# A change to a kernel

A Trainium2 kernel in raw Bass. Each change is traced through the code before it is run; then its result is given, and at the end why.

## The inputs

From the reference program:

~~~python
D_MODEL = 1024
BATCH = 1
SEQ = 256
DEPTH = 2
N_META = 16
BLK = 128
PAD = BLK - N_META
ROPE_THETA = 10000.0
EPS = 1e-6
NEG = -1e30
FOX_HEADS = 8
FOX_DH = 64
MLA_HEADS = 8
MLA_NOPE = 64
MLA_ROPE = 32
MLA_V = 64
MLA_QLORA = 384
MLA_KVLORA = 256
SWA_HEADS = 8
SWA_KV_HEADS = 2
SWA_DH = 64
WINDOW = 128
BRANCH_W = 512
N_BRANCH = 3
SPLIT_SIZES = (
    FOX_HEADS * FOX_DH, FOX_HEADS * FOX_DH, FOX_HEADS * FOX_DH, FOX_HEADS, BRANCH_W,
    MLA_QLORA, MLA_KVLORA, MLA_ROPE, BRANCH_W,
    SWA_HEADS * SWA_DH, SWA_KV_HEADS * SWA_DH, SWA_KV_HEADS * SWA_DH, BRANCH_W,
    N_BRANCH * D_MODEL,
)
N_IN = sum(SPLIT_SIZES)
MIX_W = D_MODEL // 4
N_BRANCH_2 = 4
CHUNK = 64
ROPE_BASE = 10000.0
CONV_K = 4
RET_HEADS = 4
RET_DK = MIX_W // RET_HEADS
RET_DV = MIX_W // RET_HEADS
SSD_HEADS = 4
SSD_P = MIX_W // SSD_HEADS
SSD_N = 128
SSD_GROUPS = 2
SSD_CONV_CH = MIX_W + 2 * SSD_GROUPS * SSD_N
GLA_HEADS = 4
GLA_DK = MIX_W // (2 * GLA_HEADS)
GLA_DV = MIX_W // GLA_HEADS
def setup_inputs(seed=0):
    out = dict(first_inputs(seed))
    for name, value in second_inputs(seed + 1).items():
        if name != "x":
            out[name + "_2"] = value
    return out
def setup_inputs(seed=0):
    import zlib
    import numpy as np
    out = dict(_drawn_inputs(seed))
    spreads = {}
    factors = {'norm_g': 3.106,
     'g_cq': 8.0,
     'g_ckv': 6.299,
     'sinks': 5.607,
     'ret_norm_g_2': 20.437,
     'ssd_conv_b_2': 3.099,
     'ssd_norm_g_2': 11.948,
     'gla_b_alpha_2': 3.5,
     'gla_norm_g_2': 21.0,
     'ml_conv_b_2': 7.532,
     'ml_b_i_2': 64.0,
     'ml_norm_g_2': 22.315,
     'final_norm_g_2': 7.742,
     'ffn_norm_g_2': 6.651}
    for name, (base, spread) in spreads.items():
        noise = np.random.default_rng([zlib.crc32(name.encode()), seed]).standard_normal(out[name].shape)
        drawn = base * np.exp(spread * noise) if base else spread * noise
        out[name] = jnp.asarray(drawn.astype(out[name].dtype))
    for name, factor in factors.items():
        out[name] = (out[name] * factor).astype(out[name].dtype)
    return out
~~~

## The kernel

This version passes the check below. Parts that the changes do not touch are left out, as marked.

~~~python
from contextlib import ExitStack
import numpy as np
import concourse.bass as bass
from concourse import mybir
F32 = mybir.dt.float32
F32R = mybir.dt.float32r
U32 = mybir.dt.uint32
ALU = mybir.AluOpType
ACT = mybir.ActivationFunctionType
AX = mybir.AxisListType
P = 128
D = 1024
KT = D // P
DEPTH = 2
META = 16
SEQ = 256
TA = META + SEQ
EPS = 1e-6
NEG = -1e30
THETA = 10000.0
SLOT = 2080
NSLOT = 4
NHIGH = 2
# ... lines 24 to 28 left out
EXPERTS = 8
# ... lines 30 to 35 left out
HALF = NF // 2
UPS = EXPERTS * HALF
TILES = 3 * UPS
def constants():
    f = np.float32
    cols, parts = {}, []
    def put(name, a):
        full = np.zeros((P, a.shape[1]), f)
        full[:a.shape[0]] = a
        at = sum(x.shape[1] for x in parts)
        cols[name] = (at, a.shape[1])
# ... lines 47 to 91 left out
def build(nc, a, consts, out, events):
    ccols, _, c_shared, c_first = constants()
    with ExitStack() as ctx:
        new = {}
        limit = nc.sbuf_bytes_remaining // 4 - 16
        n_low = (NSLOT + NHIGH) * SLOT + 2 * KT * TA
# ... lines 98 to 104 stand in the diff
            with nc.sbuf_tensor("memr_ring", [P, at_tail - at_ring], F32R) as memr_ring:
                pass
            with nc.sbuf_tensor("below_tail", [P, at_tail - at_ring], F32):
# ... lines 108 to 119 left out
        def carve(*shape):
            n = int(np.prod(shape))
            top[0] += n
            first = top[0] - n
            assert top[0] <= limit and (first >= n_low or top[0] <= n_low), (first, n, limit)
            if first < n_low:
                return shaped(mem_low[:, first:top[0]], shape)
            return shaped(mem_high[:, first - n_low:top[0] - n_low], shape)
        def carve_both(*shape):
            v = carve(*shape)
            lo = top[0] - int(np.prod(shape))
            if lo < n_low:
                return v, shaped(memr[:, lo:top[0]], shape)
            if lo >= at_tail:
                return shaped(mem_tail[:, lo - at_tail:top[0] - at_tail], shape), \
                    shaped(memr_tail[:, lo - at_tail:top[0] - at_tail], shape)
            return v, shaped(memr_ring[:, lo - at_ring:top[0] - at_ring], shape)
# ... lines 137 to 143 left out
        h, hl = carve_both(KT, TA)
        at_hh = top[0]
        hf, hh = high_places(KT, TA)
        assert top[0] == n_low
        x = carve(KT, TA)
# ... lines 149 to 155 stand in the diff
        asc = carve(4, TA)
        stat = carve(2, 16)
        mark = top[0] = -(-top[0] // 8) * 8
        def const(name, parts=P):
            at, n = ccols[name]
            if at < c_shared:
                return cs[0:parts, at:at + n]
            if at < c_first:
                return cs1[0:parts, at - c_shared:at - c_shared + n]
# ... lines 165 to 177 stand in the diff
        ptm = [carve(W2B) for _ in range(2)]
        ptx = [carve(TA) for _ in range(2)]
        assert top[0] <= at_sq + KT * TA
        late = asc.rearrange("p a b -> p (a b)")
# ... lines 182 to 226 left out
        raw, raw_r = map(list, zip(*[carve_both(2048) for _ in range(6)]))
# ... lines 228 to 258 left out
        banks = [ctx.enter_context(nc.psum_tensor(f"bank{i}", [P, 512], F32)) for i in range(8)]
        ACC = banks[0:2]
        SB = banks[2:4]
        TB = banks[4:6]
        XB = banks[6]
        OB = banks[7]
# ... lines 265 to 271 left out
        def sig(name, *key, by=1):
            s = family(name)
            counts[name] += by
            new[(name, *key)] = counts[name]
            value_of[0] = s, counts[name]
            return s, by
        def at(name, *key):
            return family(name), events.get((name, *key), 1)
# ... lines 280 to 286 left out
        tiles = []
# ... lines 288 to 292 left out
        def full(eng, *name):
            n = unit[name]
            eng.wait_ge(*at(f"acc_full{n % 2}", *name))
            return ACC[n % 2]
        def free(*name):
            n = unit[name]
            s = family(f"acc_free{n % 2}")
            value_of[0] = s, n // 2 + 1
            return s, 1
        def evacuated(*name):
            n = unit[name]
            return family(f"acc_free{n % 2}"), n // 2 + 1
        class Steps:
            def __init__(self, eng, own):
                self.eng, self.own, self.last = eng, own, None
            def __call__(self, ins, signal=None):
                s, by = signal or sig(self.own)
                ins.then_inc(s, by)
                self.last = value_of[0]
            def settle(self):
                if self.last:
                    self.eng.wait_ge(*self.last)
# ... lines 315 to 318 left out
        def pc(name, i=0, parts=P, at_=0):
            c, par_ = (pcol1[name][0] + i, par1) if name in pcol1 else (pcol2[name][0] + i, par2)
            return par_[at_:at_ + parts, c:c + 1]
# ... lines 322 to 345 left out
        n1, par1, pcol1 = len(param_dmas), par, pcol
        par, pcol = par2, pcol2
        vecs(layers("mix_g"), a["mix_norm_g_2"], 8)
        for nm in ("ret", "ssd", "gla", "ml"):
# ... lines 350 to 450 left out
        def mlp(pe, l):
# ... lines 452 to 462 left out
            for c, (f0, nf) in enumerate(STEPS):
                for f in range(nf):
                    F = f0 + f
# ... lines 466 to 471 left out
                    for m, k, i in order:
                        _, _, _, high, low = up_parts(F, m)
# ... lines 474 to 485 left out
        def transposes(pe, g):
# ... lines 487 to 493 left out
            for qt, (q0, nq) in enumerate(TT):
                if not q0 and c:
                    continue
                for kt in range(qt + 1):
                    k0, nk = TT[kt]
                    dst = (XB[0:nk, q0:q0 + nq], TB[g % 2][0:nk, q0 - META:q0 - META + nq],
# ... lines 500 to 519 left out
        def first_row(l):
            return META if l == DEPTH - 1 else 0
# ... lines 522 to 527 left out
        def down_tile(d):
            return 3 * d + 6 if d < UPS - 2 else TILES - UPS + d
# ... lines 530 to 659 left out
        def moe_act(act):
            A, cp = nc.scalar.activation, nc.scalar.copy
            for t in range(2):
                for c in range(2):
                    act.wait_ge(*at("htok_full", t, c))
                    cp(htok_h[:, t, 512 * c:512 * c + 512], YB[2 * t + c][:, :]).then_inc(*sig("htok_high", t, c))
            act.wait_ge(*at("top_diff"))
            A(route[:, 7, 0:2], route[:, 6, 0:2], ACT.Exp).then_inc(*sig("top_exp"))
            def high(p, n):
                act.wait_ge(family(f"m_raw{n % RAW}"), p * (16 * TILES // RAW) + 16 * (n // RAW + 1))
                act.wait_ge(*tile_done(p, n - HI))
                cp(hi_r[n % HI], raw[n % RAW]).then_inc(family("m_high"), 1)
# ... lines 672 to 675 left out
            def picked_out(p, e):
                for j in range(2):
                    act.wait_ge(family("m_picked"), p * 2 * EXPERTS + 2 * e + j + 1)
                    cp(picked[0:CAP, 512 * j:512 * j + 512], (XB, OB)[j][0:CAP, :]).then_inc(family("m_picked_out"), 1)
# ... lines 680 to 684 left out
            def y_high(p, e):
                act.wait_ge(*tile_done(p, down_tile(HALF * e + HALF - 1)))
                for j in range(2):
                    cp(ye_h[0:CAP, 512 * j:512 * j + 512], SB[j][0:CAP, :]).then_inc(family("m_y_high"), 1)
            def body(p):
                for s in range(UPS + 2):
# ... lines 691 to 693 left out
                    if s < UPS:
                        high(p, up_tile(s, 0))
                        if s == 0:
# ... lines 697 to 702 stand in the diff
                            .then_inc(family("m_tanh"), 1)
                    if c == 0 and e:
                        act.wait_ge(family("m_gt_full"), p * EXPERTS + e)
                        cp(gt_r[0:CAP, :], XB[0:CAP, 0:T]).then_inc(family("m_gt"), 1)
                    if c == 9 and e + 1 < EXPERTS:
                        picked_out(p, e + 1)
                    if c == 10 and e + 1 < EXPERTS:
                        expert_in(p, e + 1)
# ... lines 711 to 717 stand in the diff
            V = nc.vector
            S3, TS, TTn = V.scalar_tensor_tensor, V.tensor_scalar, V.tensor_tensor
# ... lines 720 to 747 left out
            for t in range(2):
                for c in range(2):
                    part = slice(512 * c, 512 * c + 512)
# ... lines 751 to 767 left out
            st(V.tensor_reduce(route[:, 15, 0:1], b[:, 0:8], AX.X, ALU.max), free("total"))
# ... lines 769 to 774 left out
            def low(p, n):
                dve.wait_ge(family("m_high"), p * TILES + n + 1)
                TTn(raw_r[n % RAW], raw[n % RAW], hi_f[n % HI], ALU.subtract).then_inc(family("m_split"), 1)
            def he_low(p, e, j):
# ... lines 779 to 781 left out
                TTn(he_l[e % 2][:, 4 * j:4 * j + 4, :], (XB, OB)[j][:, 0:4 * CAP].rearrange("p (k c) -> p k c", k=4),
                    he_f[e % 2][:, 4 * j:4 * j + 4, :], ALU.subtract).then_inc(family("m_he"), 1)
# ... lines 784 to 789 left out
            def y_low(p, e):
                for j in range(2):
                    part = slice(512 * j, 512 * j + 512)
                    dve.wait_ge(family("m_y_high"), p * 2 * EXPERTS + 2 * e + j + 1)
                    TTn(ye_l[0:CAP, part], SB[j][0:CAP, :], ye_f[0:CAP, part], ALU.subtract).then_inc(family("m_y_low"), 1)
            def add(p, e, r):
                dve.wait_ge(family("m_scattered"), p * 4 * EXPERTS + 4 * e + r + 1)
                v = x2[:, 2 * r:2 * r + 2, :]
                TTn(v, (XB, OB)[r % 2][:, :].rearrange("p (j c) -> p j c", j=2), v, ALU.add).then_inc(family("m_added"), 1)
            def body(p):
                place(p, 0)
                for s in range(UPS + 2):
# ... lines 802 to 804 left out
                    if s < UPS:
                        low(p, up_tile(s, 0))
                        if s == 0:
# ... lines 808 to 813 stand in the diff
                        S3(out=hid[2 + g % 2][0:CAP, 0:T], in0=hid[g % 2][0:CAP, 0:T], scalar=1.0,
                           in1=ACC[g % 2][0:CAP, 0:T], op0=ALU.add, op1=ALU.mult).then_inc(family("m_silu"), 1)
                        dve.wait_ge(family("m_silu"), p * UPS + g + 1)
                        S3(out=act_e[0:CAP, g % 2, :], in0=hid[2 + g % 2][0:CAP, 0:T],
                           scalar=slot_gate[0:CAP, g // HALF % 2:g // HALF % 2 + 1], in1=ACC[g % 2][0:CAP, T:2 * T], op0=ALU.mult, op1=ALU.mult).then_inc(family("m_hidden"), 1)
                    if s >= 2:
# ... lines 820 to 826 stand in the diff
                        place(p, e + 1)
                    if c == 10 and e + 1 < EXPERTS:
# ... lines 829 to 841 left out
        def _(pe):
            def open_group(name):
                n = unit[name] = len(unit)
                if n >= 2:
                    old = next(k for k, v in unit.items() if v == n - 2)
                    pe.wait_ge(*evacuated(*old))
                return ACC[n % 2]
            def gemm(name, mms, out, chunk=None):
                bank = open_group(name)
                key = fresh.pop() if fresh else None
                for i, (lhsT, rhs) in enumerate(mms):
                    if key is not None:
                        pe.wait_ge(*at("h_ready", key, i))
                    ins = pe.matmul(out(bank), lhsT, rhs, start=(i == 0), stop=(i == len(mms) - 1))
                ins.then_inc(*sig(f"acc_full{unit[name] % 2}", *name))
                if chunk is not None:
                    last_use[chunk] = (f"acc_full{unit[name] % 2}", *name)
# ... lines 859 to 863 left out
            def split_chunk(w, l, lo, hi):
                c = hi - lo
                return split_pieces(w[l][:, lo:hi], KT, c, (0, P, c) if c > P + 16 else (0, c))
            def split_pieces(src, kt, c, cuts):
# ... lines 868 to 871 left out
                high, low = hring_r[(len(splits) - 1) % NHIGH], wring_r[n % NSLOT]
                return n, first, *(v[:, 0:kt * c].rearrange("p (k c) -> p k c", k=kt) for v in (high, low))
            seen = [-1]
            def gemm3(name, ch, c0, m, operands, out, slots=tuple(range(KT)), key=None, src=(hh, hl)):
                n, first, high, low = ch
# ... lines 877 to 880 left out
                bank = open_group(name)
                key = fresh.pop() if fresh else key
                kinds = ((high, src[0], "h_high"), (high, src[1], "h_ready"), (low, src[0], None))
# ... lines 884 to 895 left out
                last_use[n] = event
                for i in range(first, tile + 1):
# ... lines 898 to 912 stand in the diff
                                w_, h_, event = kinds[i]
                                if event and name is names[0]:
                                    pe.wait_ge(*at(event, key, k))
                                ins = pe.matmul(bank[0:m, lo:n], w_[:, k, c0:c0 + m], h_[:, k, lo:n],
                                                start=(k == 0 and i == 0), stop=(k == KT - 1 and i == 2))
                        if part == (2,):
                            ins.then_inc(*sig(f"acc_full{unit[name] % 2}", *name))
                events_ = [(f"acc_full{unit[name] % 2}", *name) for name in names]
                last_use[ch[0]] = events_[1]
                for i in range(first, tile + 1):
                    if tiles[i][2] > cols[0]:
# ... lines 924 to 929 stand in the diff
                                start=(k == 0), stop=(k == KT - 1))
                if k == KT - 1:
                    ins.then_inc(*sig("sum_full", bank is OB, key))
            def feat3(name, ch, c0, m, n, lo=0, **kw):
                gemm3(name, ch, c0, m, lambda w_, h_: (w_, h_[:, lo:n]), lambda b: b[0:m, lo:n], **kw)
# ... lines 935 to 938 left out
            pe.wait_ge(*at("tables"))
            pe.wait_ge(*at("x_loaded", 2))
            xs = gates.rearrange("p a b -> p (a b)")
            for j in range(KT):
                bank = open_group(("xt", j))
# ... lines 944 to 946 left out
                ins.then_inc(*sig(f"acc_full{j % 2}", "xt", j))
            def rope2(name):
                pe.wait_ge(*evacuated(*name))
                gemm(("rot", *name), [(const("rot64"), asc[:, rope_no[name] % 2, 0:T])], lambda b: b[:, 0:T])
            def sum_squares(name, key, n, weights=None):
                bank = open_group(name)
                for k in range(KT):
                    pe.wait_ge(*at("squares", key, k))
# ... lines 955 to 957 left out
                fresh.append(key)
            def mix_sum(k):
# ... lines 960 to 978 stand in the diff
                        feat3(("z", l, 0), ch, 8, P, TA, lo=m0)
                for c in range(2):
                    ch = split_chunk(win, l, 1024 + 256 * c, 1280 + 256 * c)
                    for t, (t0, nt) in enumerate(TT):
                        tok3(("fv", l, t, c), ch, 0, 256, t0, nt)
                ch = split_chunk(win, l, 1672, 1928)
                for j in range(2):
# ... lines 986 to 996 stand in the diff
                    feat3(("z", l, 4 + j), ch, j % 2 * P, P, TA, lo=m0)
                    if j == 1:
                        if l == 0:
                            pe.wait_ge(*at("tables1"))
# ... lines 1001 to 1008 stand in the diff
                for j in range(4):
                    if j % 2 == 0:
                        ch = split_chunk(win, l, 3240 + j * P, 3240 + (j + 2) * P)
                    feat3(("wq", l, j), ch, j % 2 * P, P, TA, lo=m0)
# ... lines 1013 to 1025 left out
                for j in range(2):
                    feat3(("mr", l, j), ch, j * P, P, TA, lo=m0, slots=(0, 1, 2), key=None if j else ("low_rank", l, 0),
                          src=low_rank[1:])
# ... lines 1029 to 1034 left out
                for j in range(4):
                    feat3(("mk", l, j), ch, j * P, P, TA, slots=(3, 4), key=None if j else ("low_rank", l, 3),
                          src=low_rank[1:])
# ... lines 1038 to 1074 left out
                for j in range(KT):
                    if j % 2 == 0:
                        ch = split_chunk(a["w_out"], l, j * P, (j + 2) * P)
                    feat3(("wo", l, j), ch, j % 2 * P, P, TA, lo=m0, slots=[merged_slot(k) for k in range(KT)],
                          key=None if j else ("merged", l))
                    if l == DEPTH - 1:
                        if j == 0:
# ... lines 1082 to 1092 stand in the diff
                for t in range(2):
                    tok3((*name, t), ch, c0, m, t * P, P)
            def norm2(key):
                sum_squares(("ss2", key), key, T)
            win = a["w_in_2"]
            for l in range(DEPTH):
# ... lines 1099 to 1152 left out
                bank = open_group(("rt", l))
# ... lines 1154 to 1157 left out
                for t in range(2):
                    bank = open_group(("sxt", l, t))
# ... lines 1160 to 1208 left out
            for t in range(2):
                for c in range(2):
                    bank = open_group(("yt", t, c))
# ... lines 1212 to 1215 left out
        def _(sp):
            def ring_chunk(n):
                if n >= NSLOT:
                    sp.wait_ge(*at(*last_use[n - NSLOT]))
                for o, k, c, src in chunks[n]:
                    sp.dma_start(wring[n % NSLOT][:, o:o + k * c].rearrange("p (k c) -> p k c", k=k), src)\
                        .then_inc(*sig(f"w_loaded{n % NSLOT}", n, by=16))
            def mlp_step(c):
                f0, nf = STEPS[c]
                if c >= 3:
                    sp.wait_ge(*at("mlp_down", c - 3))
                lo, hi = f0 * P, (f0 + nf) * P
                for m, w in enumerate((a["ffn_w1_2"], a["ffn_w3_2"])):
                    sp.dma_start(mring[c % 3][:, 2048 * m:2048 * m + KT * nf * P].rearrange("p (k c) -> p k c", k=KT),
                                 w[0][:, lo:hi].rearrange("(k p) c -> p k c", p=P)).then_inc(*sig(f"mlp_w13_{c % 3}", c, by=16))
                sp.dma_start(mring[c % 3][:, 4096:4096 + nf * D].rearrange("p (k c) -> p k c", k=nf),
# ... lines 1232 to 1245 stand in the diff
                ring_chunk(n)
                if n >= params2_from[0]:
                    for dst, src in later[:6]:
                        sp.dma_start(dst, src, allow_slow_non_contiguous=True)\
                            .then_inc(*sig("mix_gains" if len(later) == len(param_dmas) - n1 else "params2", by=16))
                        later = later[1:]
            assert not later
            sp.wait_ge(*at("mix_done", 0))
# ... lines 1254 to 1257 left out
            sp.wait_ge(*at("up1", NF - 1))
# ... lines 1259 to 1261 left out
            for t in range(2):
                for c in range(2):
                    sp.wait_ge(*evacuated("yt", t, c))
                    sp.dma_start(out[0, t * P:(t + 1) * P, 512 * c:512 * c + 512], ytok[:, t, 512 * c:512 * c + 512])\
                        .then_inc(*sig("out_stored", by=16))
            sp.wait_ge(*at("out_stored"))
        @block.gpsimd
        def _(pool):
            pl = Steps(pool, "pool_own")
            pl(pool.memset(eps[:, 0:1], EPS))
# ... lines 1272 to 1277 stand in the diff
            for l in range(DEPTH):
                pool.wait_ge(*at("c_ready", l))
                for hd in range(HEADS):
                    pool.dma_start(kf[64:65, hd, :], tsc[hd:hd + 1, 3, :]).then_inc(*sig("c_moved", l, by=16))
# ... lines 1282 to 1285 left out
            pool.wait_ge(*at("pt_act", 24 * DEPTH - 1))
            pool.wait_ge(*at("o_full", 12 * DEPTH - 1))
            pool.dma_start(cs2, consts[:, c_first:c_all]).then_inc(*sig("tables2", by=16))
# ... lines 1289 to 1292 left out
            pool.wait_ge(*at("merged", DEPTH - 1, KT - 1))
# ... lines 1294 to 1297 left out
            for v in (agla, xbc[:, :, 0:3], mqk[:, :, 0:3], rows):
                pl(pool.memset(v, 0.0), sig("memory_set2", 1) if v is rows else None)
                pl.settle()
        @block.scalar
        def _(act):
            A, cp = nc.scalar.activation, nc.scalar.copy
            st = Steps(act, "act_own")
            for i, (dst, src) in enumerate(param_dmas[:n1]):
                act.dma_start(dst, src, allow_slow_non_contiguous=True).then_inc(*sig("params", i, by=16))
            act.dma_start(cs1, consts[:, c_shared:c_first]).then_inc(*sig("tables1", by=16))
            high_no = [0]
            def freed_by(i):
                s_, _, _ = tiles[i]
                if s_ < NHIGH:
# ... lines 1312 to 1314 left out
            def high_parts(until, done=None):
                while high_no[0] < until and (done is None or freed_by(high_no[0]) <= done):
# ... lines 1317 to 1324 left out
                    raw, high = (v[:, 0:kt * c].rearrange("p (k c) -> p k c", k=kt)[:, :, c0:c1]
                                 for v in (wring[n % NSLOT], hring_r[s_ % NHIGH]))
                    cp(high, raw).then_inc(*sig("w_high", i))
            def ahead(*name):
                cast_before[name] = high_no[0]
                if name in tile_of:
                    tile = tile_of[name]
                    high_parts(min(tile + 1 + AHEAD, min(e for e in phase_end[2:] if e > tile)), tile)
            def follow(*name):
                full(act, *name)
                cast_before[name] = high_no[0]
                if tile_use[tile_of[name]][1:] == name:
                    ahead(*name)
            def high_tile(key, k, src, slot, n, lo=0):
                st.settle()
                cp(hh[:, slot, lo:n], src[:, lo:n]).then_inc(*sig("h_high", key, k))
            def high_h(key, n):
                for k in range(KT):
                    act.wait_ge(*at("h_raw", key, k))
                    cp(hh[:, k, 0:n], h[:, k, 0:n]).then_inc(*sig("h_high", key, k))
            act.wait_ge(*at("memory_set"))
            def squares(key, src, n, ready, group=None, lo=0, then=None):
                for k in range(KT):
                    if group:
                        follow(*group(k))
                    act.wait_ge(*ready(k))
                    if k == 0:
                        st(A(stat[0:1, 1, 14:15], eps[0:1, 0:1], ACT.Sqrt))
# ... lines 1353 to 1358 stand in the diff
                   sig("root_done", slot, key))
            def root(name, slot, dim, n=TA, least=0, lo=0):
# ... lines 1361 to 1373 stand in the diff
                    ahead("z", l, j)
                for nm, dst, lo in (("fq", qf, m0), ("fk", kf, 0)):
                    for j in range(4):
                        b = full(act, nm, l, j)
# ... lines 1378 to 1383 left out
                    if nm == "fq":
                        act.wait_ge(*evacuated("ff", l))
# ... lines 1386 to 1389 left out
                for c in range(2):
                    for t, (t0, nt) in enumerate(TT):
                        b = full(act, "fv", l, t, c)
                        st(cp(vf[0:nt, t, 256 * c:256 * c + 256], b[0:nt, 0:256]), free("fv", l, t, c))
# ... lines 1394 to 1412 stand in the diff
                    name = "low_rank", l, i // 3 * 3
                    act.wait_ge(*at("h_raw", name, i % 3))
                    st(cp(low_rank[1][:, i, :], cqkv[:, i, :]), sig("h_high", name, i % 3))
# ... lines 1416 to 1509 left out
            for l in range(DEPTH):
# ... lines 1511 to 1593 left out
                def up_high(F, m):
# ... lines 1595 to 1601 left out
                    c, raw, _, high, _ = up_parts(F, m)
# ... lines 1603 to 1622 left out
                if l == 0:
# ... lines 1624 to 1626 left out
                    for F in range(NF):
# ... lines 1628 to 1630 left out
                        else:
                            act.wait_ge(*at("h_ready", ("ffn", l), KT - 1))
# ... lines 1633 to 1639 left out
            for t in range(2):
                for c in range(2):
                    b = full(act, "yt", t, c)
                    cp(ytok[:, t, 512 * c:512 * c + 512], b[:, :]).then_inc(*free("yt", t, c))
        @block.vector
        def _(dve):
# ... lines 1646 to 1662 stand in the diff
                st(V.reciprocal(rstd[:, slot, d0 + lo:n], rstd[:, slot, d0 + lo:n]))
                st.settle()
                for i, k in enumerate(tiles):
                    st(V.scalar_tensor_tensor(out=dst[:, k, lo:n - d0], in0=src[:, k, d0 + lo:n], scalar=pc(gcol, i),
                                              in1=rstd[:, slot, d0 + lo:n], op0=ALU.mult, op1=ALU.mult),
                       done(i) if done else None)
                if then:
                    for k in tiles:
                        then(k)
            def low_tile(key, k, src, slot, n, lo=0):
                dve.wait_ge(*at("h_high", key, k))
                st(V.tensor_tensor(hl[:, slot, lo:n], src[:, lo:n], hf[:, slot, lo:n], ALU.subtract), sig("h_ready", key, k))
            def low_h(key, k, n):
                dve.wait_ge(*at("h_high", key, k))
                st(V.tensor_tensor(hl[:, k, 0:n], h[:, k, 0:n], hf[:, k, 0:n], ALU.subtract), sig("h_ready", key, k))
            low_no = [0]
            def low_until(until):
                while low_no[0] < until:
# ... lines 1681 to 1685 left out
                    raw, high, low = (v[:, 0:kt * c].rearrange("p (k c) -> p k c", k=kt)[:, :, c0:c1]
                                      for v in (wring[n % NSLOT], hring[s_ % NHIGH], wring_r[n % NSLOT]))
                    st(V.tensor_tensor(low, raw, high, ALU.subtract), sig("w_split", i))
            def low_after(*name):
                low_until(cast_before.get(name, 0))
            def ready(*name):
                low_until(tile_of.get(name, -1) + 1)
                return full(dve, *name)
            def low_up(F, m):
                dve.wait_ge(*at("up_high", F, m))
                _, raw, high, _, low = up_parts(F, m)
                st(V.tensor_tensor(low, raw, high, ALU.subtract), sig("up_split", F, m))
            def silu_tile(l, j):
                b = ready("z", l, j)
                dve.wait_ge(*at("z_tanh", l, j))
                lo = first_row(l)
                st(V.scalar_tensor_tensor(out=zs[:, j, lo:], in0=zs[:, j, lo:], scalar=1.0, in1=b[:, lo:TA],
# ... lines 1703 to 1712 stand in the diff
                st.settle()
                if l:
# ... lines 1715 to 1725 left out
                st(V.tensor_tensor_scan(tsc[0:8, 2, :], const("ones", 8)[:, 0:1].broadcast_to((8, TA)),
                                        tsc[0:8, 3, :], 0.0, ALU.mult, ALU.add))
                for c in range(2):
                    low_after("fv", l, 2, c)
                st.settle()
# ... lines 1731 to 1738 stand in the diff
                    b = ready(*name)
                    st.settle()
                    st(V.tensor_tensor(tsc[0:m, 0, c0:], mat_src[:, c0:], cos[:, c0:], ALU.mult))
# ... lines 1742 to 1755 left out
                for i in range(5):
                    name = "low_rank", l, i // 3 * 3
                    dve.wait_ge(*at("h_high", name, i % 3))
# ... lines 1759 to 1846 left out
                for n in range(3):
                    for j in range(KT):
                        b = ready("br", l, n, j)
                        if n == 0 and j == 0:
                            dve.wait_ge(*evacuated("g", l, 23))
                        st.settle()
                        dst = sq[:, j, m0:] if n == 0 else tsc[:, j % 4, m0:]
# ... lines 1854 to 1866 left out
                if l == DEPTH - 1:
                    dve.wait_ge(*at("mix_gains"))
                    c, c_ = pcol2["final_mix_g"][0], pcol2["mix_g0"][0]
                    st(V.tensor_tensor(par2[:, c:c + 8], fg, par2[:, c_:c_ + 8], ALU.mult))
                for j in range(8):
# ... lines 1872 to 1877 stand in the diff
                dve.wait_ge(*at("params2"))
                st.settle()
                for nm, n in (("ret_g", 2), ("gla_g", 2), ("ml_g", 2), ("d", 2)):
# ... lines 1881 to 1883 left out
            def norm2(key, g, out_sig, then=None, summed=True):
                dve.wait_ge(*(at("root_done", 0, key) if summed else evacuated("ss2", key)))
# ... lines 1886 to 1906 left out
            def conv_sum(l, j):
                src, nm, jj = (xbc[:, j, :], "ssd", j) if j < 6 else (mqk[:, j - 6, :], "ml", j - 6)
# ... lines 1909 to 1919 left out
                st(V.tensor_tensor_scan(dst, const("ones")[n0:n1_, 0:1].broadcast_to((n1_ - n0, T)), src, 0.0,
                                        ALU.mult, op))
            def pair_done(l, pair):
                m, p = ORDER2[pair // 2], pair % 2
                dve.wait_ge(*at("o2_full", 8 * l + pair))
                dst = o2[:, 2 * m + p, :]
# ... lines 1926 to 2203 left out
~~~

## The check

Each version is built for the chip and then run in the instruction-level simulator with its race detector on. The run must end, and the outputs must be finite and agree with the reference within bounds. A version can fail by a data race, a semaphore race, a deadlock, NaN or inf, wrong values, a read of memory that it has not written, or a refusal by the build. The simulator fills memory that was never written with NaN and refuses most reads of bytes that still belong to an earlier tile.

## Change 1, to the kernel above

~~~diff
--- before.py
+++ after.py
@@ -98,7 +98,7 @@
         with nc.sbuf_tensor("memr", [P, n_low], F32R) as memr:
             pass
         mem_low = ctx.enter_context(nc.sbuf_tensor("mem_low", [P, n_low], F32))
-        at_ring = -(-(n_low + 2 * KT * TA + 2 * TA + 2 + c_shared + 80 + 8 * TA + 32) // 8) * 8
+        at_ring = -(-(n_low + 2 * KT * TA + 2 * TA + 4 + c_shared + 80 + 8 * TA + 32) // 8) * 8
         first_block = max(c_first - c_shared + 36 * TA, 6144 + NF * SEQ)
         at_tail = -(-(at_ring + first_block + sum(n for _, n in ccols.values()) - c_first + 620) // 8) * 8
         with nc.sbuf_tensor("below_ring", [P, at_ring - n_low], F32):
@@ -149,7 +149,7 @@
         at_sq = top[0]
         sq = carve(KT, TA)
         rstd = carve(2, TA)
-        eps = carve(2)
+        eps = carve(4)
         cs = carve(c_shared)
         par = carve(80)
         tsc = carve(4, TA)
@@ -165,13 +165,14 @@
             return cs2[0:parts, at - c_first:at - c_first + n]
         cs1 = carve(c_first - c_shared)
         gates, gates_r = carve_both(24, TA)
-        zs = carve(12, TA)
+        zs, zs_r = carve_both(12, TA)
         after_z = top[0] = mark + first_block
         qf, kf = carve(HEADS, TA), carve(HEADS, TA)
         qm, km = carve(HEADS, TA), carve(HEADS, TA)
         qw, kw = carve(HEADS, TA), carve(2, TA)
         vf, vm, vw = carve(3, 512), carve(3, 512), carve(3, P)
         cqkv = gates[:, 0:5, :]
+        raw1 = gates_r[:, 16:24, :].bitcast(F32), gates_r[:, 16:24, :], zs_r[:, 0:8, :]
         low_rank = gates_r[:, 5:10, :].bitcast(F32), gates_r[:, 5:10, :], gates_r[:, 10:15, :]
         top[0] = at_sq
         sm = [carve(432) for _ in range(2)]
@@ -697,6 +698,9 @@
                             picked_out(p, 0)
                             expert_in(p, 0)
                         high(p, up_tile(s, 1))
+                    if s == UPS:
+                        high(p, down_tile(UPS - 2))
+                        high(p, down_tile(UPS - 1))
                     if 1 <= s <= UPS:
                         act.wait_ge(*tile_done(p, up_tile(s - 1, 1)))
                         A(hid[(s - 1) % 2][0:CAP, 0:T], ACC[(s - 1) % 2][0:CAP, 0:T], ACT.Tanh, scale=0.5)\
@@ -711,7 +715,8 @@
                     if s >= 2:
                         act.wait_ge(family("m_turned"), p * UPS + s - 1)
                         cp(act_h[:, s % 2, :], TB[s % 2][:, 0:2 * CAP]).then_inc(family("m_act_high"), 1)
-                        high(p, down_tile(s - 2))
+                        if s < UPS:
+                            high(p, down_tile(s - 2))
                 y_high(p, EXPERTS - 1)
             turns(act, body)
         def moe_dve(dve, st):
@@ -808,6 +813,9 @@
                             he_low(p, 0, 0)
                             he_low(p, 0, 1)
                         low(p, up_tile(s, 1))
+                    if s == UPS:
+                        low(p, down_tile(UPS - 2))
+                        low(p, down_tile(UPS - 1))
                     if 1 <= s <= UPS:
                         g = s - 1
                         dve.wait_ge(family("m_tanh"), p * UPS + g + 1)
@@ -820,7 +828,8 @@
                         dve.wait_ge(family("m_act_high"), p * UPS + s - 1)
                         TTn(act_l[:, s % 2, :], TB[s % 2][:, 0:2 * CAP], act_f[:, s % 2, :], ALU.subtract)\
                             .then_inc(family("m_act"), 1)
-                        low(p, down_tile(s - 2))
+                        if s < UPS:
+                            low(p, down_tile(s - 2))
                     if 4 <= c < 8 and e:
                         add(p, e - 1, c - 4)
                     if c == 4 and e + 1 < EXPERTS:
@@ -898,15 +907,17 @@
                     if tiles[i][2] > c0:
                         tile_use[i] = event
                 tile_of[name] = tile
-            def gemm3_two(names, ch, cols, m, lo, n, key):
+            def gemm3_two(names, ch, cols, m, lo, n, key, src=(hh, hl), between=None):
                 first, high, low = ch[1:]
                 tile = max(i for i in range(first, len(tiles)) if tiles[i][1] < cols[1] + m)
                 for i in range(seen[0] + 1, tile + 1):
                     pe.wait_ge(*at("w_split", i))
                 seen[0] = tile
                 two = [open_group(name) for name in names]
-                kinds = ((high, hh, "h_high"), (low, hh, None), (high, hl, "h_ready"))
+                kinds = ((high, src[0], "h_high"), (low, src[0], None), (high, src[1], "h_ready"))
                 for part in ((0, 1), (2,)):
+                    if part == (2,) and between:
+                        between()
                     for name, bank, c0 in zip(names, two, cols):
                         for k in range(KT):
                             for i in part:
@@ -924,6 +935,10 @@
                         tile_use[i] = events_[0] if tiles[i][2] <= cols[1] else events_[1]
                 for name, c0 in zip(names, cols):
                     tile_of[name] = max(i for i in range(first, len(tiles)) if tiles[i][1] < c0 + m)
+            def total(bank, key, acc, n):
+                pe.wait_ge(*at("squares_added", key, bank is OB))
+                pe.matmul(bank[:, 0:n], const("ones"), acc[:, 0:n], start=True, stop=True)\
+                    .then_inc(*sig("sum_full", bank is OB, key))
             def square_sum(bank, key, k, n, lo=0, weights=None):
                 pe.wait_ge(*at("squares", key, k))
                 ins = pe.matmul(bank[:, lo:n], weights(k) if weights else const("ones"), sq[:, k, lo:n],
@@ -960,19 +975,25 @@
                 square_sum(XB, ("mix", 0), k, T, 0, lambda k: pc("final_w", k).broadcast_to((P, P)))
                 square_sum(OB, ("mix", 0), k, T)
             for l in range(DEPTH):
+                win, m0 = a["w_in"], first_row(l)
+                ch = split_chunk(win, l, 2056, 2312)
+                gemm3_two((("cq", l, 0), ("cq", l, 1)), ch, (0, P), P, m0, TA, ("raw", l), raw1[1:],
+                          (lambda: total(XB, ("raw", l), sq[:, 0, :], TA)) if l else None)
+                ch = split_chunk(win, l, 2312, 2568)
+                feat3(("cq", l, 2), ch, 0, P, TA, lo=m0, src=raw1[1:])
                 if l == 0:
-                    for k in range(KT):
-                        square_sum(XB, l, k, TA)
-                win, m0 = a["w_in"], first_row(l)
+                    pe.wait_ge(*at("tables_rest"))
+                    total(XB, ("raw", l), sq[:, 0, :], TA)
+                feat3(("cq", l, 3), ch, P, P, TA, src=raw1[1:])
+                ch = split_chunk(win, l, 2568, 2728)
+                feat3(("cq", l, 4), ch, 0, P, TA, src=raw1[1:])
+                feat3(("kr", l), ch, P, 32, TA, src=raw1[1:])
                 for nm, lo in (("fq", 0), ("fk", 512)):
                     for j in range(4):
                         if j % 2 == 0:
                             ch = split_chunk(win, l, lo + j * P, lo + (j + 2) * P)
-                        if nm == "fq" and j < 2:
-                            if j:
-                                gemm3_two((("fq", l, 0), ("fq", l, 1)), ch, (0, P), P, m0, TA, l)
-                            continue
-                        feat3((nm, l, j), ch, j % 2 * P, P, TA, lo=m0 if nm == "fq" else 0)
+                        feat3((nm, l, j), ch, j % 2 * P, P, TA, lo=m0 if nm == "fq" else 0,
+                              key=l if nm == "fq" and j == 0 else None)
                     if nm == "fq":
                         ch = split_chunk(win, l, 1536, 1672)
                         feat3(("ff", l), ch, 0, 8, TA)
@@ -986,11 +1007,6 @@
                     feat3(("z", l, 1 + j), ch, j * P, P, TA, lo=m0)
                 ch = split_chunk(win, l, 1928, 2056)
                 feat3(("z", l, 3), ch, 0, P, TA, lo=m0)
-                for j in range(5):
-                    if j % 2 == 0:
-                        ch = split_chunk(win, l, 2056 + j * P, min(2056 + (j + 2) * P, 2728))
-                    feat3(("cq", l, j), ch, j % 2 * P, P, TA, lo=m0 if j < 3 else 0)
-                feat3(("kr", l), ch, P, 32, TA)
                 for j in range(4):
                     if j % 2 == 0:
                         ch = split_chunk(win, l, 2728 + j * P, 2728 + (j + 2) * P)
@@ -1001,8 +1017,11 @@
                         pe.wait_ge(*evacuated("kr", l))
                         gemm(("krr", l), [(const("rot32", 32)[:, 0:32], asc[0:32, 3, :])], lambda b: b[0:32, 0:TA])
                         pe.wait_ge(*evacuated("cq", l, 4))
-                        gemm(("sscq", l), [(const("ones"), sq[:, k, m0:]) for k in range(3)], lambda b: b[:, m0:TA])
-                        gemm(("ssckv", l), [(const("ones"), sq[:, k, :]) for k in (3, 4)], lambda b: b[:, 0:TA])
+                        least = [eps[:, i:i + 1].broadcast_to((P, P)) for i in (2, 3)]
+                        gemm(("sscq", l), [(const("ones"), sq[:, 1 + k, m0:]) for k in range(3)] + [(least[0], sq[:, 0, m0:])],
+                             lambda b: b[:, m0:TA])
+                        gemm(("ssckv", l), [(const("ones"), sq[:, 1 + k, :]) for k in (3, 4)] + [(least[1], sq[:, 0, :])],
+                             lambda b: b[:, 0:TA])
                 def rope_group(name, m, mat, lo=m0):
                     pe.wait_ge(*evacuated(*name))
                     gemm(("rot", *name), [(const(mat, m), asc[0:m, rope_no[name] % 2, lo:])], lambda b: b[0:m, lo:TA])
@@ -1082,11 +1101,7 @@
                             pe.wait_ge(*at("final_w"))
                         else:
                             mix_sum(j - 1)
-                    elif j:
-                        square_sum(XB, l + 1, j - 1, TA)
-                if l < DEPTH - 1:
-                    square_sum(XB, l + 1, KT - 1, TA)
-                else:
+                if l == DEPTH - 1:
                     mix_sum(KT - 1)
                 phase_end.append(len(tiles))
             def tok(name, ch, c0, m):
@@ -1232,14 +1247,16 @@
                              a["ffn_w2_2"][0][lo:hi, :].rearrange("(k p) c -> p k c", p=P))\
                     .then_inc(*sig(f"mlp_w2_{c % 3}", c, by=16))
             xs = gates.rearrange("p a b -> p (a b)")
+            sp.dma_start(cs[:, 0:P], consts[:, 0:P]).then_inc(*sig("tables", by=16))
             sp.dma_start(xs[0:META, 0:D], a["meta_tokens"]).then_inc(*sig("x_loaded", 0, by=16))
             for t in range(2):
                 sp.dma_start(xs[:, (t + 1) * D:(t + 2) * D], a["x"][0, t * P:(t + 1) * P, :])\
                     .then_inc(*sig("x_loaded", t + 1, by=16))
-            sp.dma_start(cs, consts[:, 0:c_shared]).then_inc(*sig("tables", by=16))
             mid = chunks_before_ffn[0]
             later = param_dmas[n1:]
             for n in range(mid):
+                if n == 1:
+                    sp.dma_start(cs[:, P:c_shared], consts[:, P:c_shared]).then_inc(*sig("tables_rest", by=16))
                 if n == params2_from[0]:
                     sp.wait_ge(*at("o_full", 12 * DEPTH - 1))
                     sp.wait_ge(*at("y_ready", 12 * DEPTH - 1))
@@ -1272,6 +1289,9 @@
             pl.settle()
             pl(pool.memset(eps[:, 1:2], EPS * EPS))
             pl.settle()
+            for i, n in ((2, 384), (3, 256)):
+                pl(pool.memset(eps[:, i:i + 1], EPS * n / D))
+                pl.settle()
             pl(pool.memset(stat[:, :, :], 0.0))
             pl.settle()
             pl(pool.memset(qf[64:65, :, :], 1.0), sig("memory_set"))
@@ -1353,6 +1373,12 @@
                     st(A(sq[:, k, lo:n], src[:, k, lo:n], ACT.Square), sig("squares", key, k))
                     if then:
                         then(k)
+            def raw_and_square(key, raw, gain, src, k, n):
+                if k == 0:
+                    st(A(stat[0:1, 1, 14:15], eps[0:1, 0:1], ACT.Sqrt))
+                if raw is not None:
+                    st(A(raw[1][:, k, 0:n], src[:, k, 0:n], ACT.Identity, scale=pc(gain, k)), sig("h_high", key, k))
+                st(A(sq[:, k, 0:n], src[:, k, 0:n], ACT.Square), sig("squares", key, k))
             def root_of_sum(bank, key, slot, n, least=0):
                 act.wait_ge(*at("sum_full", bank is OB, key))
                 st(A(rstd[:, slot, 0:n], bank[:, 0:n], ACT.Sqrt, bias=eps[:, least:least + 1], scale=1.0 / D),
@@ -1361,13 +1387,37 @@
                 b = full(act, *name)
                 st(A(rstd[:, slot, lo:n], b[:, lo:n], ACT.Sqrt, bias=eps[:, least:least + 1], scale=1.0 / dim), free(*name))
             for l in range(DEPTH):
-                squares(l, x, TA, lambda k: evacuated("wo", l - 1, k) if l else evacuated("xt", k),
-                        (lambda k: ("wo", l - 1, k)) if l else None)
+                if l == 0:
+                    act.wait_ge(*at("params", 0))
+                for k in range(KT):
+                    if l:
+                        full(act, "wo", l - 1, k)
+                        if k < KT - 1:
+                            follow("wo", l - 1, k)
+                    act.wait_ge(*(evacuated("wo", l - 1, k) if l else evacuated("xt", k)))
+                    raw_and_square(("raw", l), raw1, f"norm_g{l}", x, k, TA)
+                    if l and k == KT - 1:
+                        follow("wo", l - 1, k)
                 if l == 0:
                     high_parts(AHEAD)
-                root_of_sum(XB, l, 0, TA)
-                high_h(l, TA)
                 m0 = first_row(l)
+                def high_some(tiles):
+                    for k in tiles:
+                        act.wait_ge(*at("h_raw", l, k))
+                        cp(hh[:, k, :], h[:, k, :]).then_inc(*sig("h_high", l, k))
+                if l:
+                    root_of_sum(XB, ("raw", l), 0, TA)
+                for j in range(5):
+                    b = full(act, "cq", l, j)
+                    lo = m0 if j < 3 else 0
+                    st(cp(cqkv[:, j, lo:], b[:, lo:TA]))
+                    st(A(sq[:, 1 + j, lo:], b[:, lo:TA], ACT.Square), free("cq", l, j))
+                    ahead("cq", l, j)
+                    if l == 0 and j == 2:
+                        root_of_sum(XB, ("raw", l), 0, TA)
+                    if j >= 3:
+                        high_some(range(4 * j - 12, 4 * j - 8))
+                follow("kr", l)
                 def z_tile(j):
                     b = full(act, "z", l, j)
                     st(A(zs[:, j, m0:], b[:, m0:TA], ACT.Tanh, scale=0.5), sig("z_tanh", l, j))
@@ -1394,19 +1444,10 @@
                     ahead("fv", l, 2, c)
                 for j in range(1, 4):
                     z_tile(j)
-                for j in range(5):
-                    b = full(act, "cq", l, j)
-                    lo = m0 if j < 3 else 0
-                    st(cp(cqkv[:, j, lo:], b[:, lo:TA]))
-                    st(A(sq[:, j, lo:], b[:, lo:TA], ACT.Square), free("cq", l, j))
-                    ahead("cq", l, j)
-                b = full(act, "kr", l)
-                st(cp(asc[0:32, 3, :], b[0:32, 0:TA]), free("kr", l))
-                ahead("kr", l)
                 z_tile(4)
                 z_tile(5)
-                root(("sscq", l), 0, 384, lo=m0)
-                root(("ssckv", l), 1, 256)
+                root(("sscq", l), 0, 384, lo=m0, least=1)
+                root(("ssckv", l), 1, 256, least=1)
                 z_tile(6)
                 z_tile(7)
                 for i in range(5):
@@ -1646,17 +1687,23 @@
             V = nc.vector
             st = Steps(dve, "dve_own")
             dve.wait_ge(*at("memory_set"))
+            fg, fw = (par1[:, pcol1[name][0]:pcol1[name][0] + 8] for name in ("final_g", "final_w"))
+            def raw_low(key, raw, gain, src, k, n):
+                dve.wait_ge(*at("h_high", key, k))
+                st(V.scalar_tensor_tensor(out=raw[2][:, k, 0:n], in0=src[:, k, 0:n], scalar=pc(gain, k),
+                                          in1=raw[0][:, k, 0:n], op0=ALU.mult, op1=ALU.subtract), sig("h_ready", key, k))
+            def add_square(key, k, n):
+                dve.wait_ge(*at("squares", key, k))
+                if k:
+                    st.settle()
+                    st(V.tensor_tensor(sq[:, 0, 0:n], sq[:, 0, 0:n], sq[:, k, 0:n], ALU.add),
+                       sig("squares_added", key, False) if k == KT - 1 else None)
             for j in range(KT):
                 b = full(dve, "xt", j)
                 st(V.tensor_copy(x[:, j, :], b[:, 0:TA]), free("xt", j))
-            dve.wait_ge(*at("params", n1 - 1))
-            for l in range(DEPTH):
-                c = pcol1[f"negsink{l}"][0]
-                st(V.tensor_scalar(par1[:, c:c + 8], par1[:, c - 8:c], -1.0, None, ALU.mult))
-            fg, fw = (par1[:, pcol1[name][0]:pcol1[name][0] + 8] for name in ("final_g", "final_w"))
-            st(V.tensor_tensor(fw, fg, fg, ALU.mult))
-            st.settle()
-            st(V.tensor_scalar(fw, fw, EPS, None, ALU.add), sig("final_w"))
+            dve.wait_ge(*at("params", 0))
+            for k in range(KT):
+                raw_low(("raw", 0), raw1, "norm_g0", x, k, TA)
             def normalise(root, slot, gcol, src, dst, tiles, done, n=TA, d0=0, lo=0, then=None):
                 dve.wait_ge(*root)
                 st.settle()
@@ -1703,10 +1750,32 @@
                                           op0=ALU.add, op1=ALU.mult), free("z", l, j))
                 low_after("z", l, j)
             low_until(AHEAD - 1)
+            for k in range(KT):
+                add_square(("raw", 0), k, TA)
             for l in range(DEPTH):
                 m0 = first_row(l)
-                normalise(at("root_done", 0, l), 0, f"norm_g{l}", x, h, range(KT), lambda k: sig("h_raw", l, k),
-                          then=lambda k: low_h(l, k, TA))
+                if l == 0:
+                    low_after("cq", l, 0)
+                    low_after("cq", l, 1)
+                normalise(at("root_done", 0, ("raw", l)), 0, f"norm_g{l}", x, h, range(KT), lambda k: sig("h_raw", l, k))
+                low_after("cq", l, 0)
+                low_after("cq", l, 1)
+                for j in (2, 3):
+                    for k in range(4 * j - 8, 4 * j - 4):
+                        low_h(l, k, TA)
+                    low_after("cq", l, j)
+                low_after("cq", l, 4)
+                if l == 0:
+                    dve.wait_ge(*at("params", n1 - 1))
+                    for i in range(DEPTH):
+                        c = pcol1[f"negsink{i}"][0]
+                        st(V.tensor_scalar(par1[:, c:c + 8], par1[:, c - 8:c], -1.0, None, ALU.mult))
+                    st(V.tensor_tensor(fw, fg, fg, ALU.mult))
+                    st.settle()
+                    st(V.tensor_scalar(fw, fw, EPS, None, ALU.add), sig("final_w"))
+                b = ready("kr", l)
+                st(V.tensor_tensor(asc[0:32, 3, :], b[0:32, 0:TA], rstd[0:32, 0, :], ALU.mult), free("kr", l))
+                low_after("kr", l)
                 for j in range(4):
                     low_after("fq", l, j)
                 b = ready("ff", l)
@@ -1731,8 +1800,6 @@
                 st(V.tensor_scalar(tsc[0:8, 3, :], tsc[0:8, 2, :], -(64 ** 0.5), None, ALU.mult), sig("c_ready", l))
                 for j in range(1, 4):
                     silu_tile(l, j)
-                for j in range(5):
-                    low_after("cq", l, j)
                 silu_tile(l, 4)
                 silu_tile(l, 5)
                 def rope(name, m, cos, sin, mat_src, outs, done, c0=m0):
@@ -1872,6 +1939,10 @@
                     b = ready("wo", l, j)
                     st(V.scalar_tensor_tensor(out=x[:, j, m0:], in0=b[:, m0:TA], scalar=0.5, in1=x[:, j, m0:],
                                               op0=ALU.mult, op1=ALU.add), free("wo", l, j))
+                    if l < DEPTH - 1:
+                        for k in range(max(j - 1, 0), j if j < KT - 1 else KT):
+                            raw_low(("raw", l + 1), raw1, f"norm_g{l + 1}", x, k, TA)
+                            add_square(("raw", l + 1), k, TA)
                     low_after("wo", l, j)
             S3, TS, TTn = V.scalar_tensor_tensor, V.tensor_scalar, V.tensor_tensor
             def scaled_gains(l):
~~~

### Trace

1. Hunks in order.
- `at_ring` and `eps`: two more words.
- `zs` becomes a pair with an F32R view. `raw1` is gates 16..23 (high part) and zs 0..7 (low part).
- MoE ACT and DVE: the last two down tiles are cast and split at `s == UPS`, on the `m_high` and `m_split` counters.
- `gemm3_two` gains `src` and `between`. `total` is new (PE, XB, `squares_added`, `sum_full`).
- PE layer loop: cq and kr come first, from `raw1`. fq loses its pair form. sscq and ssckv read `sq[1+k]` plus an eps row times `sq[0]`. The XB square sums go.
- SP: tables split into `tables` and `tables_rest`.
- Pool: eps[2], eps[3].
- ACT: `raw_and_square`, cq evacuation moved up into `sq[1+j]`, kr moved to DVE.
- DVE: `raw_low`, `add_square`, reordered splits, sink and `final_w` work moved, kr scaling, raw work inside wo.

2. Space. x and sq are 2*KT*TA, rstd is 2*TA, eps 4, par 80, tsc and asc 8*TA, stat 32: these match the new `at_ring` term for term. Growth is at most a few words after rounding to 8. `zs` lies after `cs1` and gates, inside `first_block` (36*TA), so `memr_ring` covers it. Closed.

3. Does `raw1` overlap live data? The initial `xs` uses gates words 0..3071, and `raw1` starts at 16*272 = 4352. cqkv holds gates 0..4, low_rank 5..14. For layer 1 the raw writes follow `evacuated("wo", 0, k)`, and wo follows the merging that used the gates and the z tiles. Tanh into zs 0 follows `full(act, "z", l, 0)`, whose matmuls come after cq and kr on PE, and the Trainium skill says matmuls complete in program order. Closed.

4. MoE order. At `s = UPS` both engines process down tiles UPS-2 and UPS-1, in that order. The old order at s = UPS and UPS+1 gave the same sequence with no other tile between, since `up_tile` calls stop at s < UPS. `down_tile` gives TILES-2 and TILES-1 there, so the counts in `low` (`p * TILES + n + 1`) stay in step. Closed.

5. The eps algebra. cq now comes from x*g without the root, so its root needs sum(raw²)/384 + EPS*(mean x² + EPS). The extra matmul adds EPS*384/1024 * sum x², which after 1/384 is EPS*mean x², and `least=1` adds EPS². ssckv likewise. kr is multiplied by `rstd[0:32, 0, :]` before krr waits on its evacuation, and only later does ACT overwrite slot 0 for sscq. Closed.

6. Layer 1 feed. DVE trip j=0 runs no raw work, j=1 runs k=0, j=7 runs k=6 and 7. `raw_low` waits for `h_high`, which ACT raises after `evacuated("wo", 0, k)`, so x[k] is complete. `total` runs in `between` after `squares_added`. ACT reaches its cq loop only after `root_of_sum(XB, ("raw", 1), ...)`, so `sq[1..5]` are overwritten after every add. Ordered for l = 1.

7. Layer 0 lacks that order. ACT writes `st(A(sq[:, 1 + j, lo:], b[:, lo:TA], ACT.Square), free("cq", l, j))` at j=0 and j=1, while `root_of_sum` for l=0 is called only at j=2, after `sq[3]` is written. DVE reads those slots in `sq[:, 0, 0:n] + sq[:, k, 0:n]` of `add_square`. What orders ACT's write of `sq[1]` after DVE's read at k=1?

8. ACT's only wait there is `full(act, "cq", 0, 0)`. PE's waits before that signal are `tables`, `x_loaded`, the evacuations of the xt tiles, `h_high` and `h_ready` of `("raw", 0)` for k=0..7, and `w_split` of tiles 0 and 1 (the chunk is 256 wide, cut at 0, 128, 256). DVE's order is: eight `raw_low`, `low_until(AHEAD - 1)`, eight `add_square`. So `h_ready` 7 precedes all the adds. `between` is None at l=0, so PE does not wait for `squares_added` until after cq 2. The remaining candidate is `w_split` of tile 1.

9. Tile 1 is split in `low_until(AHEAD - 1)` when AHEAD is 3 or more, before the adds. When AHEAD is 2, it is split in `low_after("cq", 0, 0)`, after them. The line that sets AHEAD is left out, so both cases need testing against other lines.

10. AHEAD = 2, at the layer boundary. Let wo 6 use tile t; wo 7 uses t+1, and the cq pair t+2 and t+3. `ahead("wo", 0, 6)` casts tiles below t+1+2, so up to t+2. `follow("wo", 0, 7)` records `cast_before` before its own casts, so `low_after("wo", 0, 7)` splits only up to t+2. DVE then enters `normalise(at("root_done", 0, ("raw", 1)), ...)` before `low_after("cq", 1, 0)`. PE sits in `gemm3_two` waiting for `w_split` of t+3, before `between` runs `total`. The root never comes: a deadlock. With AHEAD = 3, t+3 is cast after wo 6 and split after wo 7, and the pair proceeds. So the layer 1 ordering works only with AHEAD of at least 3, which also fits `low_until(AHEAD - 1)` covering both tiles of the first pair.

11. With AHEAD at least 3, then, cq 0's completion carries no DVE event later than the split of tile 1. ACT's `sq[1]` write and DVE's k=1 read are unordered, and `sq[2]` at cq 1 likewise. `ahead` and `high_parts` add no wait on `squares_added` in the printed lines. In time the adds probably come first, since PE has dozens of matmuls to run, but no semaphore says so. The finding stands as a data race on SBUF.

12. Remaining places. `const("ones")` is used by `total` after `tables_rest`. eps[2:4] are set by Pool before `memory_set`, and ACT waits on that before feeding PE. A broadcast lhsT of step 0 has the same form as the `final_w` weights. Root sums read `sq[0]`, whose last add is signalled by `squares_added`, True for `bank is OB` only in the key; both sides use False. Closed.

13. Forecast. The layer 0 overwrite of `sq[1]` and `sq[2]`, ahead of any wait on `squares_added`, comes first, within the opening projection. The alternative value of AHEAD would give a hang instead, at layer 1. The layout, algebra and MoE counts hold. A detector that follows semaphores should report the race.

Verdict before the run: it fails with a data race (chance of passing: 13 in 100).

### Result

The version failed with a semaphore race.

~~~text
SemaphoreRace: Activation (I-18851) waits for semaphore $190 params >= 16, which can be met by Activation (I-18841) (incremented it to 16) and also by Activation (I-18847) (incremented it to 112): on hardware the wait may pass after either.
~~~

## Trying a fix

The message sets ACT's wait `params >= 16` against two ACT increments: I-18841 to 16, the first transfer, and I-18847 to 112 = 7*16, the seventh. ACT starts all `param_dmas[:n1]` on one semaphore, nothing between them, and completion is not FIFO per issuing engine, so 16 names no transfer. The change replaced one full wait, `at("params", n1 - 1)`, by `at("params", 0)` on ACT and, with the same slip, on DVE. Both need a count no uncounted increment can meet. The full count supplies it without a new semaphore or reliance on where `norm_g` stands in the left-out list. Step 7's overwrite of `sq[1]` and `sq[2]` is a separate fault, unordered if AHEAD is likely 3 or more; ACT gets the missing layer 0 wait on `squares_added`.

~~~diff
--- before.py
+++ after.py
@@ -1389,5 +1389,5 @@
             for l in range(DEPTH):
                 if l == 0:
-                    act.wait_ge(*at("params", 0))
+                    act.wait_ge(*at("params", n1 - 1))
                 for k in range(KT):
                     if l:
@@ -1408,4 +1408,6 @@
                 if l:
                     root_of_sum(XB, ("raw", l), 0, TA)
+                else:
+                    act.wait_ge(*at("squares_added", ("raw", l), False))
                 for j in range(5):
                     b = full(act, "cq", l, j)
@@ -1702,5 +1704,5 @@
                 b = full(dve, "xt", j)
                 st(V.tensor_copy(x[:, j, :], b[:, 0:TA]), free("xt", j))
-            dve.wait_ge(*at("params", 0))
+            dve.wait_ge(*at("params", n1 - 1))
             for k in range(KT):
                 raw_low(("raw", 0), raw1, "norm_g0", x, k, TA)
~~~

Only the whole set of parameter transfers reaches the new count, and ACT has issued them all before it waits. The added wait cannot close a cycle: DVE's eight adds need only squares and casts that ACT has already issued. No space or semaphore is added. What remains is a further fault, hidden so far, in the reordered projections or in left-out lines, such as a buffer reuse or a deadlock at the layer boundary; a pass is likelier than not. Chance of passing: 72 in 100.

The patched version passed the check.

The pass confirms the full count on `params`; the patched version was not run on a chip. It cures the wait with more order than needed: layer 0's casts give up their start before the other transfers land. The hunk for `squares_added` rests on the left-out `AHEAD` and was not tested alone. Three corrections: the full wait was moved later on DVE, not replaced; ACT's wait for key 0 is new and replaced none; and `if k:` makes seven adds, not eight.

## Why change 1 failed

The Trainium skill's page "DMA: Bandwidth & Descriptors" decides it: completion is not FIFO per issuing engine, and DMAs in flight on one semaphore can fill a count before the awaited data has landed. The wait that the message names is ACT's for key 0. Before the change, DVE waited after its `xt` copies for `at("params", n1 - 1)`, which needs every increment. On a chip, `pc(gain, k)` could be read before the gains arrive and give wrong values (not run).

The trace in hindsight. Step 1 did not list the new waits on `params`, and step 12, "Remaining places", closed without visiting them. The forecast was a data race, whereas the check reported a semaphore race. The sign to look for was a wait on key 0 where the same family is elsewhere awaited with `n1 - 1`.

Steps 7 to 11 named a second fault, the layer 0 writes `sq[:, 1 + j, lo:]` against `add_square`. No run reached a verdict on it, and it remains likely for an `AHEAD` of at least 3. The patched version orders these writes after the adds by a wait on `squares_added`, so its pass does not show whether the check would have reported them.

Step 10 did not weigh the cap that `ahead` passes to `high_parts`, `min(e for e in phase_end[2:] if e > tile)`. That cap can only lower the number of tiles cast, so it does not lift the deadlock found for `AHEAD = 2`. The patched version keeps the same waits in `gemm3_two` and the same order of `low_after` and `normalise` on DVE, and did not hang, which agrees with the step's choice of an `AHEAD` of at least 3.

To carry over. When a wait counts only some of several DMAs that share one semaphore, check that each other increment is ordered after the wait or after the increments that it counts; otherwise add that order, wait for the full count, or give the awaited transfer its own semaphore.
